# A change to a kernel

A Trainium2 kernel in Tile. Each change is traced through the code before it is run; then its result is given, and at the end why.

## The inputs

From the reference program:

~~~python
D_MODEL = 2048
BATCH = 1
SEQ = 256
DEPTH = 1
GRID_W = 64
NA_HEADS = 8
NA_HEAD_DIM = 128
NA_WIN_ROWS = 8
NA_WIN_COLS = 16
NA_WIDTH = NA_HEADS * NA_HEAD_DIM
MLA_HEADS = 8
MLA_Q_RANK = 512
MLA_KV_RANK = 512
MLA_NOPE_DIM = 128
MLA_ROPE_DIM = 64
MLA_V_DIM = 128
MLA_QK_DIM = MLA_NOPE_DIM + MLA_ROPE_DIM
MLA_WIDTH = MLA_HEADS * MLA_V_DIM
ROPE_THETA = 10000.0
Q_BLOCK = 128
D_FF = 5632
PL_DIM = 256
NORM_EPS = 1e-6
NEG_INF = -1e30
IN_SIZES = (NA_WIDTH, NA_WIDTH, NA_WIDTH, MLA_Q_RANK, MLA_KV_RANK, MLA_ROPE_DIM, D_MODEL, D_MODEL)
N_IN = NA_WIDTH * 3 + MLA_Q_RANK + MLA_KV_RANK + MLA_ROPE_DIM + 2 * D_MODEL
kernel_name = "hybrid_na2d_mla_macaron_encoder"
_first_inputs = setup_inputs
_narrow_inputs = setup_inputs
~~~

The reference program's inputs, by name, type and shape:

~~~text
x: float32 [1, 256, 2048]
p: float32 [1, 1, 256, 256]
ffn1_norm: float32 [1, 2048]
ffn1_w_gate: float32 [1, 2048, 5632]
ffn1_w_up: float32 [1, 2048, 5632]
ffn1_w_down: float32 [1, 5632, 2048]
mix_norm: float32 [1, 2048]
w_in: float32 [1, 2048, 8256]
q_a_norm: float32 [1, 512]
w_uq: float32 [1, 512, 1536]
kv_a_norm: float32 [1, 512]
w_ukv: float32 [1, 512, 2048]
na_rpb: float32 [1, 8, 15, 31]
w_branch_a: float32 [1, 1024, 2048]
w_branch_b: float32 [1, 1024, 2048]
w_out: float32 [1, 2048, 2048]
ffn2_norm: float32 [1, 2048]
ffn2_w_gate: float32 [1, 2048, 5632]
ffn2_w_up: float32 [1, 2048, 5632]
ffn2_w_down: float32 [1, 5632, 2048]
pl_norm: float32 [1, 2048]
w_pl: float32 [1, 256, 2048]
w_pl_gate: float32 [1, 2048, 2048]
final_norm: float32 [2048]
~~~

## The kernel

This version passes the check below.

~~~python
from contextlib import ExitStack
import concourse.bass as bass
import concourse.tile as tile
from concourse import mybir
from concourse._compat import with_exitstack
F32 = mybir.dt.float32
F32R = mybir.dt.float32r
I32 = mybir.dt.int32
AF = mybir.ActivationFunctionType
ALU = mybir.AluOpType
AX = mybir.AxisListType
P = 128
T = 256
D = 2048
FF = 5632
NC_FF = FF // 512
EPS = 1e-6
PARTS = ((0, 4), (4, 8), (8, 11))
SEVEN = {2, 4, 6}
MLA_SCALE = 192 ** -0.5
NA_SCALE = 128 ** -0.5
@with_exitstack
def encoder_kernel(ctx, tc, x, p, ffn1_norm, ffn1_w_gate, ffn1_w_up, ffn1_w_down, mix_norm, w_in,
                   q_a_norm, w_uq, kv_a_norm, w_ukv, na_rpb, w_branch_a, w_branch_b, w_out,
                   ffn2_norm, ffn2_w_gate, ffn2_w_up, ffn2_w_down, pl_norm, w_pl, w_pl_gate,
                   final_norm, rope_cos, rope_sin, out):
    nc = tc.nc
    ctx.enter_context(tc.manual_schedule())
    cst = ctx.enter_context(tc.tile_pool(name="cst", bufs=1))
    act = ctx.enter_context(tc.tile_pool(name="act", bufs=1))
    mem = ctx.enter_context(tc.tile_pool(name="mem", bufs=1))
    tmp = ctx.enter_context(tc.tile_pool(name="tmp", bufs=2))
    psum = ctx.enter_context(tc.tile_pool(name="psum", bufs=1, space=bass.MemoryType.PSUM))
    V, S, G, PE = nc.vector, nc.scalar, nc.gpsimd, nc.tensor
    count = [0]
    def nm(s):
        count[0] += 1
        return f"{s}_{count[0]}"
    XPLACE = [("X0", 0), ("X0", 1), ("X2", 0), ("X3", 0), ("X4", 0), ("X3", 1), ("X6", 0), ("X7", 0)]
    HPLACE = [("H0", 0), ("H0", 1), ("H1", 0), ("H4", 0), ("H2", 0), ("H4", 1), ("H3", 0), ("H5", 0)]
    SLOT = ["X6", "X7", "H0", "H1", "H2", "W4", "W5", "H3", "H4", "H5", "Z"]
    def piece(tag, shape, dt=F32):
        return mem.tile(shape, dt, tag=tag, name=nm(tag))
    def slot(i, shape, dt=F32):
        return piece(SLOT[i], shape, dt)
    seven_on = [False]
    turn = {"acc": 0, "side": 0, "raw": 0}
    def psum_tile(i):
        return psum.tile([P, 512], F32, tag=f"B{i}", name=nm(f"B{i}"))
    def bank():
        turn["side"] += 1
        if seven_on[0]:
            return psum_tile((1, 2, 0)[turn["side"] % 3])
        return psum_tile(4 + turn["side"] % 4)
    def acc_bank():
        turn["acc"] += 1
        return psum_tile((turn["acc"] - 1) % 4)
    def raw_piece(shape):
        turn["raw"] += 1
        return piece(f"R{turn['raw'] % 3}", shape)
    grans = []
    tasks = {}
    step = [0]
    free = [f"W{i}" for i in range(6)]
    def at(d, fn):
        tasks.setdefault(step[0] + d, []).append(fn)
    def split(hi, lo, r):
        S.copy(hi, r)
        V.tensor_tensor(out=lo, in0=r, in1=hi.bitcast(F32), op=ALU.subtract)
    def triple(o, x, hi, lo, start, stop):
        xh, xl = x
        PE.matmul(o, xl, hi, start=start, stop=False)
        PE.matmul(o, xh, hi, start=False, stop=False)
        PE.matmul(o, xh, lo, start=False, stop=stop)
    class Unit:
        def __init__(self, src, K, N, xop, evac, by_token=False, xtile=None):
            self.src, self.K, self.N, self.xop, self.evac, self.by_token = src, K, N, xop, evac, by_token
            self.xtile = xtile or (lambda kt, t: tuple(a[:, t * P:t * P + P] for a in xop(kt)))
            self.per = 1024 // N
            self.load = 2 * self.per if N == 512 else self.per
            self.raw = self.ps = None
            self.kept = []
            self.early = not grans
            if self.early:
                self.load = 2
            for k0 in range(0, K, self.per):
                grans.append(Granule(self, k0, min(self.per, K - k0)))
    class Granule:
        pool = 4
        def __init__(self, u, k0, nk):
            self.u, self.k0, self.nk = u, k0, nk
            self.apart = u.by_token and k0 // nk > 3
            self.need = 0 if self.apart else 1
            self.tags = []
        def conv(self):
            u, k0, nk = self.u, self.k0, self.nk
            if k0 % u.load == 0:
                n = min(u.load, u.K - k0)
                if u.early and k0 < 12:
                    if k0 % 4 == 0:
                        u.space = piece(f"H{k0 // 4}", [P, 4, u.N])
                    u.raw = u.space[:, k0 % 4:k0 % 4 + 2, :]
                else:
                    u.raw = raw_piece([P, n, u.N])
                nc.sync.dma_start(u.raw, u.src(k0, n))
            r = u.raw[:, k0 % u.load:k0 % u.load + nk, :]
            both = slot(k0 // nk, [P, 2, nk, u.N], F32R) if self.apart else \
                piece(self.tags[0], [P, 2, nk, u.N], F32R)
            self.hi, self.lo = both[:, 0], both[:, 1]
            split(self.hi, self.lo, r)
        def matmuls(self):
            u, k0, nk, hi, lo = self.u, self.k0, self.nk, self.hi, self.lo
            if k0 == 0:
                u.ps = [acc_bank() for _ in range(2 if u.N == 512 else 1)]
            ps = u.ps
            for k in range(nk):
                kt = k0 + k
                if u.N < 512:
                    xh, xl = u.xop(kt)
                    o = ps[0][0:u.N, 0:T]
                    PE.matmul(o, hi[:, k, :], xl, start=(kt == 0), stop=False)
                    PE.matmul(o, hi[:, k, :], xh, start=False, stop=False)
                    PE.matmul(o, lo[:, k, :], xh, start=False, stop=(kt == u.K - 1))
                    continue
                one = u.by_token and kt >= 4
                for t in range(1 if one else 2):
                    triple(ps[t], u.xtile(kt, t), hi[:, k, :], lo[:, k, :], kt == 0, kt == u.K - 1)
                if one:
                    u.kept.append((kt, hi[:, k, :], lo[:, k, :]))
            if k0 + nk == u.K:
                if not u.by_token:
                    u.evac(ps)
                    return
                u.evac(ps, 0)
                for kt, a, b in u.kept:
                    triple(ps[1], u.xtile(kt, 1), a, b, False, kt == u.K - 1)
                u.evac(ps, 1)
    def unit(*a, **k):
        Unit(*a, **k)
    class Block:
        def __init__(self, srcs, form, n, done):
            self.srcs, self.form, self.done = srcs, form, done
            self.q = {}
            self.begun = set()
            self.last = max(i for i in SEVEN if i < n)
            for i in range(n):
                if i in SEVEN:
                    grans.append(SevenA(self, i))
                    grans.append(SevenB(self, i))
                else:
                    grans.append(Plain(self, i, i == n - 1))
        def early(self):
            q = self.q
            self.u, self.v = tmps("t")
            self.w, self.c = tmps("pt")
            S.copy(self.u, q[1])
            V.tensor_tensor(out=self.w, in0=q[6], in1=self.u, op=ALU.add)
            V.tensor_tensor(out=self.v, in0=q[7], in1=self.w, op=ALU.add)
            V.tensor_tensor(out=self.c, in0=q[5], in1=self.v, op=ALU.subtract)
            V.tensor_tensor(out=self.w, in0=q[5], in1=self.w, op=ALU.subtract)
        def late(self):
            q = self.q
            def first():
                V.tensor_tensor(out=self.u, in0=q[2], in1=self.u, op=ALU.add)
                V.tensor_tensor(out=self.v, in0=q[4], in1=self.v, op=ALU.add)
            def rest():
                V.tensor_tensor(out=self.c, in0=q[8], in1=self.c, op=ALU.add)
                V.tensor_tensor(out=self.w, in0=q[3], in1=self.w, op=ALU.add)
                self.done(self.u, self.w, self.v, self.c)
            return first, rest
        def load(self, i, raw):
            for w in range(2):
                d = raw[:, 2 * w:2 * w + 2, :]
                nc.sync.dma_start(d if w == 0 else d[:, ::-1, :], self.srcs[w](2 * i, 2))
        def add(self, n, x, hi, lo, stop):
            if n not in self.q:
                self.q[n] = psum_tile({1: 0, 6: 1, 7: 2, 3: 3, 2: 4, 4: 5, 5: 6, 8: 7}[n])
            triple(self.q[n], x, hi, lo, n not in self.begun, stop)
            self.begun.add(n)
    class Pair:
        pool, need = 6, 2
        def __init__(self, blk, i, end=False):
            self.blk, self.i, self.end, self.tags = blk, i, end, []
        def hilo(self, n):
            self.hi = piece(self.tags[0], [P, n, 512], F32R)
            self.lo = piece(self.tags[1], [P, n, 512], F32R)
    raws = {}
    class Plain(Pair):
        def conv(self):
            raw = raw_piece([P, 4, 512])
            self.blk.load(self.i, raw)
            self.hilo(4)
            split(self.hi, self.lo, raw)
        def matmuls(self):
            b, hi, lo = self.blk, self.hi, self.lo
            seven_on[0] = True
            f = b.form(self.i)
            for n, ws, fs in ((2, (0, 1), (1, 2)), (4, (0, 1), (0, 3)), (8, (3, 2), (0, 3)), (3, (3, 2), (1, 2))):
                for k in range(2):
                    b.add(n, f(fs[k]), hi[:, ws[k], :], lo[:, ws[k], :], self.end and k == 1)
            if self.end:
                return b.late()
    class SevenA(Pair):
        def conv(self):
            raw = raw_piece([P, 4, 512])
            raws[id(self.blk), self.i] = raw
            self.blk.load(self.i, raw)
            self.hilo(3)
            split(self.hi, self.lo, raw[:, 0:3, :])
            V.tensor_tensor(out=raw[:, 0:4:3, :], in0=raw[:, 0:3:2, :],
                            in1=raw[:, 3:4, :].to_broadcast([P, 2, 512]), op=ALU.add)
            V.tensor_tensor(out=raw[:, 2, :], in0=raw[:, 0, :], in1=raw[:, 2, :], op=ALU.add)
            V.tensor_tensor(out=raw[:, 1, :], in0=raw[:, 2, :], in1=raw[:, 1, :], op=ALU.add)
        def matmuls(self):
            b, hi, lo = self.blk, self.hi, self.lo
            seven_on[0] = True
            f = b.form(self.i)
            for n, w, x in ((1, 0, 1), (2, 1, 2), (3, 2, 6)):
                b.add(n, f(x), hi[:, w, :], lo[:, w, :], n == 1 and self.i == b.last)
    class SevenB(Pair):
        def conv(self):
            raw = raws.pop((id(self.blk), self.i))
            self.hilo(4)
            split(self.hi[:, 0:4:3, :], self.lo[:, 0:4:3, :], raw[:, 0:4:3, :])
            split(self.hi[:, 1:3, :], self.lo[:, 1:3, :], raw[:, 1:3, :])
        def matmuls(self):
            b, hi, lo = self.blk, self.hi, self.lo
            f = b.form(self.i)
            for n, w, x in ((5, 0, 4), (7, 3, 7), (4, 1, 3), (6, 2, 5)):
                b.add(n, f(x), hi[:, w, :], lo[:, w, :], n in (5, 6, 7) and self.i == b.last)
            if self.i == b.last:
                at(1, b.early)
    def rows(w, c0, N=512):
        def src(k0, nk):
            return w[k0 * P:(k0 + nk) * P, c0:c0 + N].rearrange("(k p) n -> p k n", p=P)
        return src
    ident = cst.tile([P, P], F32, name="ident")
    G.memset(ident, 1.0)
    G.affine_select(out=ident, in_=ident, pattern=[[1, P]], compare_op=ALU.is_equal,
                    fill=0.0, base=0, channel_multiplier=-1)
    grow = cst.tile([72, P], F32, name="grow")
    warm = cst.tile([P, 1], F32, name="warm")
    S.activation(warm, ident[:, 0:1], AF.Sigmoid)
    h = act.tile([P, 2, D], F32, name="h")
    xr = x[0].rearrange("(t p) d -> p t d", p=P)
    nc.sync.dma_start(h[:, :, 0:256], xr[:, :, 0:256])
    off = 0
    gcol = {}
    for nme, g in (("ffn1", ffn1_norm), ("mix", mix_norm), ("ffn2", ffn2_norm), ("pl", pl_norm),
                   ("qa", q_a_norm), ("kva", kv_a_norm)):
        n = g.shape[-1] // P
        (S if off == 0 else G).dma_start(grow[off:off + n, :], g[0].rearrange("(k p) -> k p", p=P))
        gcol[nme] = off
        off += n
    cosT = cst.tile([P, 2, 32], F32, name="cosT")
    sinT = cst.tile([P, 2, 32], F32, name="sinT")
    G.dma_start(cosT, rope_cos.rearrange("(t p) d -> p t d", p=P))
    G.dma_start(sinT, rope_sin.rearrange("(t p) d -> p t d", p=P))
    gT = cst.tile([P, 72], F32, name="gT")
    def gains(a, b):
        gps = bank()
        PE.transpose(gps[:, 0:b], grow[0:b, :], ident[0:b, 0:b])
        V.tensor_copy(gT[:, a:b], gps[:, a:b])
    xT = {}
    def split_bank(ps, dst, j, gc):
        hi = dst[:, 0, 2 * j:2 * j + 2, :]
        lo = dst[:, 1, 2 * j:2 * j + 2, :]
        if gc is None:
            S.copy(hi, ps.rearrange("p (k t) -> p k t", k=2))
            V.tensor_tensor(out=lo, in0=ps.rearrange("p (k t) -> p k t", k=2), in1=hi.bitcast(F32), op=ALU.subtract)
            return
        for k in range(2):
            g = gT[:, gc + 2 * j + k:gc + 2 * j + k + 1]
            S.activation(hi[:, k, :], ps[:, k * T:k * T + T], AF.Copy, scale=g)
        for k in range(2):
            g = gT[:, gc + 2 * j + k:gc + 2 * j + k + 1]
            pk = ps[:, k * T:k * T + T]
            V.scalar_tensor_tensor(out=lo[:, k, :], in0=pk, scalar=g, in1=hi[:, k, :].bitcast(F32),
                                   op0=ALU.mult, op1=ALU.subtract)
    def transpose_chunk(srcs, dst, gc=None, js=(0, 1)):
        for j in js:
            ps = bank()
            for k in range(2):
                for t in range(2):
                    PE.transpose(ps[:, k * T + t * P:k * T + t * P + P],
                                 srcs[t][:, (2 * j + k) * P:(2 * j + k + 1) * P], ident)
            split_bank(ps, dst, j, gc)
    def new_xT(n, gname, js=(0, 1)):
        if 0 in js:
            xT[n] = piece(("X0", "X2", "X3", "X4")[n], [P, 2, 4, T], F32R)
        transpose_chunk([h[:, t, n * 512:n * 512 + 512] for t in range(2)], xT[n], gcol[gname] + 4 * n, js)
    forms = {}
    def sums(a, o):
        def both(out, x, y, op):
            V.tensor_tensor(out=out, in0=x, in1=y, op=op)
        both(o[:, 0, :], a[:, 0, :], a[:, 3, :], ALU.subtract)
        both(o[:, 3, :], a[:, 1, :], a[:, 0, :], ALU.subtract)
        both(o[:, 1, :], o[:, 0, :], a[:, 1, :], ALU.subtract)
        both(o[:, 2, :], a[:, 2, :], o[:, 1, :], ALU.add)
    def plain_tiles(src, i):
        ps = bank()
        for j, (k, t) in enumerate(((0, 1), (0, 0), (1, 0), (1, 1))):
            PE.transpose(ps[:, j * P:j * P + P], src(t, 2 * i + k), ident)
        return ps
    def h_tile(t, kt):
        return h[:, t, kt * P:kt * P + P]
    shared = {}
    def place(where, i):
        tag, half = where[i]
        if i in SEVEN:
            return piece(tag, [P, 2, 8, P], F32R)
        if half == 0:
            shared[tag] = piece(tag, [P, 2, 2, 4, P], F32R)
        return shared[tag][:, half]
    def scaled(o, ps, gc):
        if gc is None:
            S.copy(o, ps)
            return
        for k in range(2):
            S.activation(o[:, k * T:k * T + T], ps[:, k * T:k * T + T], AF.Copy, scale=gT[:, gc + k:gc + k + 1])
    def plain_form(f, ps, gc):
        hi, lo = [f[:, b, 0:4, :].rearrange("p a b -> p (a b)") for b in range(2)]
        scaled(hi, ps, gc)
        if gc is None:
            V.tensor_tensor(out=lo, in0=ps, in1=hi.bitcast(F32), op=ALU.subtract)
            return
        for k in range(2):
            c = slice(k * T, k * T + T)
            V.scalar_tensor_tensor(out=lo[:, c], in0=ps[:, c], scalar=gT[:, gc + k:gc + k + 1],
                                   in1=hi[:, c].bitcast(F32), op0=ALU.mult, op1=ALU.subtract)
    def make_form(where, i, j, src, gc=None):
        ps = plain_tiles(src, j)
        f = place(where, i)
        if i not in SEVEN:
            plain_form(f, ps, gc)
            return f
        z = piece("Z", [P, 8, P])
        scaled(z[:, 0:4, :].rearrange("p a b -> p (a b)"), ps, gc)
        sums(z[:, 0:4, :], z[:, 4:8, :])
        split(f[:, 0, 1:8], f[:, 1, 1:8], z[:, 1:8, :])
        return f
    def new_forms(n, gname):
        for i in (2 * n, 2 * n + 1):
            forms[i] = make_form(XPLACE, i, i, h_tile, gcol[gname] + 2 * i)
    zs = []
    def first_form(i):
        ps = plain_tiles(h_tile, i)
        f = forms[i] = place(XPLACE, i)
        if i not in SEVEN:
            plain_form(f, ps, 2 * i)
            return
        if not zs:
            zs.append(piece("Z", [P, 4, 4, P]))
        z = zs[0][:, i // 2]
        scaled(z.rearrange("p a b -> p (a b)"), ps, 2 * i)
        split(f[:, 0, 0:4], f[:, 1, 0:4], z)
    def more_form(i):
        e = tmp.tile([P, 4, P], F32, tag="pt", name=nm("e"))
        sums(zs[0][:, i // 2], e)
        at(1, lambda: split(forms[i][:, 0, 4:8], forms[i][:, 1, 4:8], e))
    def first_tile(kt, t):
        f = forms[kt // 2]
        n = ((1, 0), (2, 3))[kt % 2][t]
        return f[:, 0, n, :], f[:, 1, n, :]
    def form_of(table):
        def form(i):
            f = table[i]
            return lambda n: (f[:, 0, n, :], f[:, 1, n, :])
        return form
    def xop(kt):
        d = xT[kt // 4]
        return d[:, 0, kt % 4, :], d[:, 1, kt % 4, :]
    def square_sum(src, o):
        j = tmp.tile([P, 512], F32, tag="s", name=nm("sq"))
        S.activation(j, src, AF.Square, accum_out=o)
    def small(shape, dt=F32, tag=None):
        return cst.tile(shape, dt, tag=tag or nm("c"), name=nm("sm"))
    def rsqrt(z, n):
        k1 = small([P, n], I32, tag=f"rk1{n}")
        k2 = small([P, n], I32, tag=f"rk2{n}")
        zh = small([P, n], tag=f"rzh{n}")
        w = small([P, n], tag=f"rw{n}")
        V.tensor_scalar(out=k1, in0=z.bitcast(I32), scalar1=1, scalar2=None, op0=ALU.logical_shift_right)
        V.tensor_scalar(out=zh, in0=z, scalar1=-0.5, scalar2=None, op0=ALU.mult)
        V.tensor_scalar(out=k2, in0=k1, scalar1=-1.0, scalar2=float(0x5F3759DF), op0=ALU.mult, op1=ALU.add)
        y = k2.bitcast(F32)
        r = small([P, n])
        for k in range(3):
            yn = r if k == 2 else small([P, n], tag=f"ry{n}{k}")
            if n == 1:
                V.scalar_tensor_tensor(out=w, in0=zh, scalar=y, in1=y, op0=ALU.mult, op1=ALU.mult)
            else:
                V.tensor_tensor(out=w, in0=zh, in1=y, op=ALU.mult)
                V.tensor_tensor(out=w, in0=w, in1=y, op=ALU.mult)
            V.scalar_tensor_tensor(out=yn, in0=w, scalar=1.5, in1=y, op0=ALU.add, op1=ALU.mult)
            y = yn
        return r
    def rstd_of(ss, n):
        z = small([P, 2], tag="rz")
        V.tensor_scalar(out=z, in0=ss, scalar1=1.0 / n, scalar2=EPS, op0=ALU.mult, op1=ALU.add)
        return rsqrt(z, 2)
    stats = {}
    def stat_chunk(phase, n):
        if phase not in stats:
            stats[phase] = small([P, 2, 4])
        for t in range(2):
            square_sum(h[:, t, n * 512:n * 512 + 512], stats[phase][:, t, n:n + 1])
    rstd = {}
    def stat_done(phase):
        s2 = small([P, 2], tag="rs2")
        V.tensor_reduce(out=s2, in_=stats[phase], axis=AX.X, op=ALU.add)
        r = rstd[phase] = rstd_of(s2, D)
        if phase in ("ffn1", "ffn2"):
            half[phase] = small([P, 2])
            V.tensor_scalar(out=half[phase], in0=r, scalar1=0.5, scalar2=None, op0=ALU.mult)
    half = {}
    def next_stat(phase, n, d):
        def f():
            stat_chunk(phase, n)
            if n == 3:
                stat_done(phase)
        at(d, f)
    def next_norm(phase, n):
        at(1, lambda: new_forms(n, phase))
        next_stat(phase, n, 2)
    def tmps(tag):
        return [tmp.tile([P, 512], F32, tag=tag, name=nm(tag)) for _ in range(2)]
    def ffn(phase, wg, wu, wd, nxt):
        hidden = {}
        def hidden_forms(c, a, d):
            m = c % 4
            def tr(j):
                i = 2 * m + j
                hidden[i] = make_form(HPLACE, i, j, lambda t, kt: a[t][:, kt * P:kt * P + P])
            for j in range(2):
                at(d[j], lambda j=j: tr(j))
        def gated(c):
            def done(c11, c12, c21, c22):
                r, rh = rstd[phase], half[phase]
                s = tmps("s")
                for t, (g, u) in enumerate(((c11, c12), (c21, c22))):
                    S.activation(s[t], g, AF.Silu, scale=r[:, t:t + 1])
                    V.scalar_tensor_tensor(out=u, in0=u, scalar=rh[:, t:t + 1], in1=s[t],
                                           op0=ALU.mult, op1=ALU.mult)
                hidden_forms(c, [c12, c22], (1, 1))
            return done
        def added(n, final):
            def done(c11, c12, c21, c22):
                for k, t, o in ((n, 0, c11), (n, 1, c21), (n + 1, 0, c12), (n + 1, 1, c22)):
                    hs = h[:, t, k * 512:k * 512 + 512]
                    if final:
                        V.tensor_tensor(out=hs, in0=hs, in1=o, op=ALU.add)
                    else:
                        G.dma_start(hs, o, accum_op=ALU.add)
                if not final:
                    return
                if n == 0:
                    at(1, lambda: new_xT(0, nxt))
                    at(1, lambda: new_xT(1, nxt, (0,)))
                    at(2, lambda: new_xT(1, nxt, (1,)))
                    next_stat(nxt, 0, 2)
                    next_stat(nxt, 1, 3)
                else:
                    at(2, lambda: new_xT(2, nxt))
                    at(3, lambda: new_xT(3, nxt))
                    next_stat(nxt, 2, 4)
                    next_stat(nxt, 3, 5)
            return done
        hold = {}
        def gate_evac(ps):
            at(4, lambda: gate_late(ps))
        def gate_late(ps):
            r = rstd[phase]
            hold["a"] = tmps("t")
            for t in range(2):
                S.activation(hold["a"][t], ps[t], AF.Silu, scale=r[:, t:t + 1])
        def up_evac(ps):
            rh = half[phase]
            a = hold.pop("a")
            for t in range(2):
                V.scalar_tensor_tensor(out=a[t], in0=ps[t], scalar=rh[:, t:t + 1], in1=a[t],
                                       op0=ALU.mult, op1=ALU.mult)
            hidden_forms(0, a, (1, 2))
        for c0, c1 in PARTS:
            for c in range(c0, c1):
                if grans:
                    Block([rows(wg, c * 512), rows(wu, c * 512)], form_of(forms), 8, gated(c))
                else:
                    unit(rows(wg, 0), 16, 512, None, gate_evac, xtile=first_tile)
                    unit(rows(wu, 0), 16, 512, None, up_evac, xtile=first_tile)
            part = wd[c0 * 512:c1 * 512]
            for n in (0, 2):
                Block([rows(part, n * 512), rows(part, n * 512 + 512)], form_of(hidden), 2 * (c1 - c0),
                      added(n, c1 == NC_FF))
    def mixer():
        M = {}
        lat = {}
        def lat_evac(which, sl):
            def f(ps):
                r = rstd["mix"]
                z = tmps("t")
                ss = small([P, 2], tag="lss" + which)
                for t in range(2):
                    V.tensor_scalar(out=z[t], in0=ps[t], scalar1=r[:, t:t + 1], scalar2=None, op0=ALU.mult)
                def tr():
                    lat[which] = slot(sl, [P, 2, 4, T], F32R)
                    transpose_chunk(z, lat[which], gcol[which])
                    for t in range(2):
                        square_sum(z[t], ss[:, t:t + 1])
                    rstd[which] = rstd_of(ss, 512)
                at(1, tr)
            return f
        def lop(which):
            def f(kt):
                d = lat[which]
                return d[:, 0, kt, :], d[:, 1, kt, :]
            return f
        def rope(dst, src, t, heads, w1, w2):
            x1, x2 = src[:, :, 0:32], src[:, :, 32:64]
            c = cosT[:, t, :][:, None, :].to_broadcast([P, heads, 32])
            s = sinT[:, t, :][:, None, :].to_broadcast([P, heads, 32])
            V.tensor_tensor(out=dst[:, :, 0:32], in0=x1, in1=c, op=ALU.mult)
            V.tensor_tensor(out=w1, in0=x2, in1=s, op=ALU.mult)
            V.tensor_tensor(out=dst[:, :, 32:64], in0=x2, in1=c, op=ALU.mult)
            V.tensor_tensor(out=w2, in0=x1, in1=s, op=ALU.mult)
            V.tensor_tensor(out=dst[:, :, 0:32], in0=dst[:, :, 0:32], in1=w1, op=ALU.subtract)
            V.tensor_tensor(out=dst[:, :, 32:64], in0=dst[:, :, 32:64], in1=w2, op=ALU.add)
        def kr_evac(ps):
            krT = tmp.tile([64, T], F32, tag="s", name=nm("krT"))
            V.tensor_copy(krT, ps[0][0:64, 0:T])
            def tr1():
                r = rstd["mix"]
                b = bank()
                for t in range(2):
                    PE.transpose(b[:, t * 64:t * 64 + 64], krT[:, t * P:t * P + P], ident[0:64, 0:64])
                kr = []
                for t in range(2):
                    z = tmp.tile([P, 1, 64], F32, tag="s", name=nm("krz"))
                    V.tensor_scalar(out=z[:, 0, :], in0=b[:, t * 64:t * 64 + 64], scalar1=r[:, t:t + 1], scalar2=None,
                                    op0=ALU.mult)
                    o = tmp.tile([P, 2, 64], F32, tag="pt", name=nm("kro"))
                    w = small([P, 2, 32], tag="krw")
                    rope(o[:, 0:1, :], z, t, 1, w[:, 0:1, :], w[:, 1:2, :])
                    V.tensor_copy(o[:, 1, :], o[:, 0, :])
                    kr.append(o)
                def tr2():
                    M["qk_r"] = slot(6, [P, 6, T])
                    G.memset(M["qk_r"][64:128, 4, :], 0.0)
                    G.memset(M["qk_r"][0:64, 5, :], 0.0)
                    b2 = bank()
                    for t in range(2):
                        PE.transpose(b2[:, t * P:t * P + P], kr[t].rearrange("p a d -> p (a d)"), ident)
                    V.tensor_copy(M["qk_r"][0:64, 4, :], b2[0:64, 0:T])
                    V.tensor_copy(M["qk_r"][64:128, 5, :], b2[64:128, 0:T])
                at(2, tr2)
            at(1, tr1)
        def ukv_evac(u):
            def f(ps):
                if u == 0:
                    M["knv"] = [slot(2 + t, [P, 8, 256]) for t in range(2)]
                    M["knT"] = slot(4, [P, 8, T])
                for t in range(2):
                    o = M["knv"][t][:, 2 * u:2 * u + 2, :]
                    S.activation(o, ps[t].rearrange("p (a b) -> p a b", a=2), AF.Copy, scale=rstd["kva"][:, t:t + 1])
                def tr():
                    b = bank()
                    for j in range(2):
                        for t in range(2):
                            PE.transpose(b[:, j * T + t * P:j * T + t * P + P], M["knv"][t][:, 2 * u + j, 0:P], ident)
                    V.tensor_copy(M["knT"][:, 2 * u:2 * u + 2, :], b.rearrange("p (a b) -> p a b", a=2))
                at(1, tr)
            return f
        def uq_evac(u):
            def f(ps):
                if u == 0:
                    M["q"] = [slot(7 + t, [P, 1536]) for t in range(2)]
                    M["qnT"] = slot(5, [P, 8, T])
                for t in range(2):
                    S.activation(M["q"][t][:, u * 512:u * 512 + 512], ps[t], AF.Copy, scale=rstd["qa"][:, t:t + 1])
                if u == 2:
                    q3 = [q.rearrange("p (h d) -> p h d", d=192) for q in M["q"]]
                    def qn(j):
                        def g():
                            b = bank()
                            for k in range(2):
                                for t in range(2):
                                    PE.transpose(b[:, k * T + t * P:k * T + t * P + P], q3[t][:, 2 * j + k, 0:P], ident)
                            S.copy(M["qnT"][:, 2 * j:2 * j + 2, :], b.rearrange("p (a b) -> p a b", a=2))
                        return g
                    qr = []
                    def rp():
                        for t in range(2):
                            o = tmp.tile([P, 8, 64], F32, tag="s", name=nm("qro"))
                            w = tmp.tile([P, 2, 8, 32], F32, tag="pt", name=nm("qrw"))
                            rope(o, q3[t][:, :, P:192], t, 8, w[:, 0], w[:, 1])
                            qr.append(o)
                    def rt():
                        for j in range(2):
                            b = bank()
                            for k in range(2):
                                for t in range(2):
                                    v = qr[t].rearrange("p h d -> p (h d)")
                                    PE.transpose(b[:, k * T + t * P:k * T + t * P + P],
                                                 v[:, (2 * j + k) * P:(2 * j + k + 1) * P], ident)
                            V.tensor_copy(M["qk_r"][:, 2 * j:2 * j + 2, :], b.rearrange("p (a b) -> p a b", a=2))
                    at(1, rp)
                    for j in range(4):
                        at(1 + j, qn(j))
                    at(4, rt)
                    mla_attention(6)
            return f
        def softmax_pair(holder, key, kind):
            src = holder[key]
            v3 = src.rearrange("p (a b) -> p a b", a=2)
            mx = small([P, 2], tag="mx" + str(key))
            V.tensor_reduce(out=mx, in_=v3, axis=AX.X, op=ALU.max)
            nb = small([P, 2], tag="nb" + str(key))
            sc = MLA_SCALE if kind == "mla" else 1.0
            V.tensor_scalar(out=nb, in0=mx, scalar1=-sc, scalar2=None, op0=ALU.mult)
            def ex():
                sm = small([P, 2], tag="sm" + str(key))
                rc = small([P, 2], tag="rc" + str(key))
                pr = src if kind == "na" else tmp.tile([P, 512], F32, tag="s", name=nm("P"))
                for j in range(2):
                    S.activation(pr[:, j * T:j * T + T], src[:, j * T:j * T + T], AF.Exp, bias=nb[:, j:j + 1],
                                 scale=sc, accum_out=sm[:, j:j + 1])
                V.reciprocal(out=rc, in_=sm)
                for j in range(2):
                    V.tensor_scalar(out=pr[:, j * T:j * T + T], in0=pr[:, j * T:j * T + T], scalar1=rc[:, j:j + 1],
                                    scalar2=None, op0=ALU.mult)
                holder[key] = pr
            at(1, ex)
        def pv_steps(heads, holder, vsl, dst, reverse):
            pts = []
            def B():
                for j in range(2):
                    b = bank()
                    for kt in range(2):
                        for t in range(2):
                            PE.transpose(b[:, kt * T + t * P:kt * T + t * P + P],
                                         holder[t][:, j * T + kt * P:j * T + kt * P + P], ident)
                    pt = tmp.tile([P, 2, T], F32, tag="pt", name=nm("PT"))
                    if reverse:
                        V.tensor_copy(pt.rearrange("p k (a b) -> p (k a) b", b=64),
                                      b.rearrange("p (a b) -> p a b", b=64)[:, :, ::-1])
                    else:
                        S.copy(pt, b.rearrange("p (a b) -> p a b", a=2))
                    pts.append(pt)
            def C():
                b = bank()
                for j in range(2):
                    for kt in range(2):
                        PE.matmul(b[:, j * T:j * T + T], vsl(heads[j], kt), pts[j][:, kt, :],
                                  start=(kt == 0), stop=(kt == 1))
                b3 = b.rearrange("p (a b) -> p a b", a=2)
                sel = slice(heads[0], heads[1] + 1, heads[1] - heads[0])
                hi, lo = dst[0][:, sel, :], dst[1][:, sel, :]
                S.copy(hi, b3)
                V.tensor_tensor(out=lo, in0=b3, in1=hi.bitcast(F32), op=ALU.subtract)
            return B, C
        def mla_attention(d0):
            def start():
                M["ob"] = [slot(i, [P, 8, T], F32R) for i in range(2)]
            at(d0, start)
            def run(pair, d):
                holder = {}
                heads = [4 * (pair // 2) + pair % 2 + 2 * j for j in range(2)]
                def A(t):
                    def g():
                        b = bank()
                        c = slice(t * P, t * P + P)
                        for j in range(2):
                            hd = heads[j]
                            PE.matmul(b[:, j * T:j * T + T], M["qnT"][:, hd, c], M["knT"][:, hd, :], start=True, stop=False)
                            PE.matmul(b[:, j * T:j * T + T], M["qk_r"][:, hd // 2, c],
                                      M["qk_r"][:, 4 + hd % 2, :], start=False, stop=True)
                        holder[t] = b
                        softmax_pair(holder, t, "mla")
                    return g
                at(d, A(0))
                at(d + 1, A(1))
                def rest():
                    B, C = pv_steps(heads, holder, lambda hd, kt: M["knv"][kt][:, hd, P:256], M["ob"], False)
                    B()
                    at(1, C)
                at(d + 3, rest)
            for pair in range(4):
                run(pair, d0 + 5 * pair)
            def bias():
                M["bias"] = [slot(2 + t, [P, 8, 4, 64]) for t in range(2)]
                for r in range(4):
                    bt = M["bias"][r // 2][64 * (r % 2):64 * (r % 2) + 64]
                    for i in range(4):
                        G.dma_start(bt[:, :, i, :],
                                    bass.AP(tensor=na_rpb.tensor, offset=na_rpb.offset + (7 - r + i) * 31 + 15 - 63,
                                            ap=[[1, 64], [465, 8], [1, 64]]))
                for r in range(4):
                    q = M["bias"][r // 2][64 * (r % 2):64 * (r % 2) + 64].rearrange("p a i c -> p (a i) c")
                    G.affine_select(out=q[:, :, 0:48], in_=q[:, :, 0:48], pattern=[[0, 32], [1, 48]],
                                    compare_op=ALU.is_ge, fill=-1e30, base=-55, channel_multiplier=1)
                    G.affine_select(out=q[:, :, 16:64], in_=q[:, :, 16:64], pattern=[[0, 32], [-1, 48]],
                                    compare_op=ALU.is_ge, fill=-1e30, base=54, channel_multiplier=-1)
            at(d0 + 21, bias)
        def na_qk_evac(which, u, sl):
            def f(ps):
                r = rstd["mix"]
                if u == 0:
                    M[which] = slot(sl, [P, 8, T])
                z = tmps("t")
                for t in range(2):
                    V.tensor_scalar(out=z[t], in0=ps[t], scalar1=r[:, t:t + 1], scalar2=None, op0=ALU.mult)
                def tr():
                    for j in range(2):
                        b = bank()
                        for k in range(2):
                            for t in range(2):
                                PE.transpose(b[:, k * T + t * P:k * T + t * P + P],
                                             z[t][:, (2 * j + k) * P:(2 * j + k + 1) * P], ident)
                        o = M[which][:, 4 * u + 2 * j:4 * u + 2 * j + 2, :]
                        if which == "nq":
                            V.tensor_copy(o.rearrange("p h (a b) -> p (h a) b", b=64),
                                          b.rearrange("p (a b) -> p a b", b=64)[:, :, ::-1])
                        else:
                            S.copy(o, b.rearrange("p (a b) -> p a b", a=2))
                at(1, tr)
            return f
        def na_v_evac(u):
            def f(ps):
                if u == 0:
                    M["nv"] = slot(9, [P, 2, 1024])
                for t in range(2):
                    S.activation(M["nv"][:, t, u * 512:u * 512 + 512], ps[t], AF.Copy, scale=rstd["mix"][:, t:t + 1])
                if u == 1:
                    na_attention(10)
            return f
        def na_attention(d0):
            def start():
                M["oa"] = [slot(6, [P, 8, T], F32R), slot(10, [P, 8, T], F32R)]
            at(d0, start)
            def run(pair, d):
                holder = {}
                heads = [2 * pair, 2 * pair + 1]
                def A(t):
                    def g():
                        b = bank()
                        c = slice(t * P, t * P + P)
                        for j in range(2):
                            hd = 2 * pair + j
                            PE.matmul(b[:, j * T:j * T + T], M["nq"][:, hd, c], M["nk"][:, hd, :], start=True, stop=True)
                        s = tmp.tile([P, 512], F32, tag="s", name=nm("P"))
                        V.scalar_tensor_tensor(out=s, in0=b, scalar=NA_SCALE,
                                               in1=M["bias"][t][:, 2 * pair:2 * pair + 2].rearrange("p a i c -> p (a i c)"),
                                               op0=ALU.mult, op1=ALU.add)
                        holder[t] = s
                        softmax_pair(holder, t, "na")
                    return g
                at(d, A(0))
                at(d + 1, A(1))
                def rest():
                    B, C = pv_steps(heads, holder, lambda hd, kt: M["nv"][:, kt, hd * P:hd * P + P], M["oa"], True)
                    B()
                    at(1, C)
                at(d + 3, rest)
            for pair in range(4):
                run(pair, d0 + 5 * pair)
        def gb_evac(n):
            def f(ps):
                if n == 0:
                    M["sgb"] = [slot(4 + t, [P, D]) for t in range(2)]
                for t in range(2):
                    S.activation(M["sgb"][t][:, n * 512:n * 512 + 512], ps[t], AF.Sigmoid, scale=rstd["mix"][:, t:t + 1])
            return f
        hold = {}
        def ga_evac(n):
            def f(ps):
                hold["s"] = tmps("s")
                for t in range(2):
                    S.activation(hold["s"][t], ps[t], AF.Sigmoid, scale=rstd["mix"][:, t:t + 1])
            return f
        def ya_evac(n):
            def f(ps):
                hold["t"] = tmps("t")
                for t in range(2):
                    V.tensor_tensor(out=hold["t"][t], in0=ps[t], in1=hold["s"][t], op=ALU.mult)
            return f
        def yb_evac(n):
            def f(ps):
                a = hold["t"]
                w = tmps("s")
                for t in range(2):
                    V.tensor_tensor(out=w[t], in0=ps[t], in1=M["sgb"][t][:, n * 512:n * 512 + 512], op=ALU.mult)
                    V.tensor_tensor(out=a[t], in0=a[t], in1=w[t], op=ALU.add)
                def tr():
                    M[("m", n)] = slot([7, 8, 9, 2][n], [P, 2, 4, T], F32R)
                    transpose_chunk(a, M[("m", n)])
                at(1, tr)
            return f
        def oop(key):
            def f(kt):
                o = M[key]
                return o[0][:, kt, :], o[1][:, kt, :]
            return f
        def mop(kt):
            d = M[("m", kt // 4)]
            return d[:, 0, kt % 4, :], d[:, 1, kt % 4, :]
        def wout_evac(n):
            def f(ps):
                for t in range(2):
                    hs = h[:, t, n * 512:n * 512 + 512]
                    V.tensor_tensor(out=hs, in0=ps[t], in1=hs, op=ALU.add)
                next_norm("ffn2", n)
            return f
        wi = w_in[0]
        unit(rows(wi, 3584), 16, 512, xop, lat_evac("kva", 0))
        unit(rows(wi, 4096, 64), 16, 64, xop, kr_evac)
        unit(rows(wi, 3072), 16, 512, xop, lat_evac("qa", 1))
        for u in range(4):
            unit(rows(w_ukv[0], u * 512), 4, 512, lop("kva"), ukv_evac(u))
        for u in range(3):
            unit(rows(w_uq[0], u * 512), 4, 512, lop("qa"), uq_evac(u))
        for u in range(2):
            unit(rows(wi, u * 512), 16, 512, xop, na_qk_evac("nq", u, 7))
        for u in range(2):
            unit(rows(wi, 1024 + u * 512), 16, 512, xop, na_qk_evac("nk", u, 8))
        for u in range(2):
            unit(rows(wi, 2048 + u * 512), 16, 512, xop, na_v_evac(u))
        for n in range(4):
            unit(rows(wi, 6208 + n * 512), 16, 512, xop, gb_evac(n))
        for n in range(4):
            unit(rows(wi, 4160 + n * 512), 16, 512, xop, ga_evac(n))
            unit(rows(w_branch_a[0], n * 512), 8, 512, oop("oa"), ya_evac(n))
            unit(rows(w_branch_b[0], n * 512), 8, 512, oop("ob"), yb_evac(n))
        for n in range(4):
            unit(rows(w_out[0], n * 512), 16, 512, mop, wout_evac(n))
    def embedding():
        E = {}
        def start():
            E["p"] = slot(4, [P, 2, 256])
            G.dma_start(E["p"], p[0, 0].rearrange("(t p) d -> p t d", p=P))
            E["fg"] = slot(1, [P, D])
            G.dma_start(E["fg"], final_norm[None, :].to_broadcast([P, D]))
            E["hg"] = [slot(2 + t, [P, D]) for t in range(2)]
        def ptr():
            E["pT"] = slot(0, [P, 2, 2, T], F32R)
            b = bank()
            for k in range(2):
                for t in range(2):
                    PE.transpose(b[:, k * T + t * P:k * T + t * P + P], E["p"][:, t, k * P:k * P + P], ident)
            split_bank(b, E["pT"], 0, None)
        def gate_evac(n):
            def f(ps):
                E["s"] = tmps("s")
                for t in range(2):
                    S.activation(E["s"][t], ps[t], AF.Sigmoid, scale=rstd["pl"][:, t:t + 1])
            return f
        def gained(n, t):
            c = slice(n * 512, n * 512 + 512)
            V.tensor_tensor(out=E["hg"][t][:, c], in0=h[:, t, c], in1=E["fg"][:, c], op=ALU.mult)
        def pl_evac(n):
            def f(ps):
                a = tmps("t")
                c = slice(n * 512, n * 512 + 512)
                for t in range(2):
                    V.tensor_tensor(out=a[t], in0=ps[t], in1=E["s"][t], op=ALU.mult)
                def add():
                    for t in range(2):
                        hs = h[:, t, c]
                        V.tensor_tensor(out=hs, in0=hs, in1=a[t], op=ALU.add)
                def rest():
                    stat_chunk("fin", n)
                def gain():
                    for t in range(2):
                        gained(n, t)
                    if n == 2:
                        s3 = small([P, 2])
                        V.tensor_reduce(out=s3, in_=stats["fin"][:, :, 0:3], axis=AX.X, op=ALU.add)
                        E["s3"] = small([P, 2])
                        V.tensor_scalar(out=E["s3"], in0=s3, scalar1=D * EPS, scalar2=None, op0=ALU.add)
                at(1, add)
                at(2, rest)
                at(4, gain)
            return f
        def last_pl_evac(ps):
            last = slot(8, [P, 2, 512])
            E["t"] = [last[:, t, :] for t in range(2)]
            V.tensor_copy(E["t"][0], ps[0])
            S.copy(E["t"][1], ps[1])
        def last_gate_evac(ps, t):
            s = tmp.tile([P, 512], F32, tag="s", name=nm("s"))
            sq = tmp.tile([P, 512], F32, tag="pt", name=nm("sq"))
            a = E["t"][t]
            ss = small([P, 2])
            for i in range(2):
                c = slice(256 * i, 256 * i + 256)
                hs = h[:, t, 1536 + 256 * i:1536 + 256 * i + 256]
                if i == 0:
                    for b in range(2):
                        cb = slice(256 * b, 256 * b + 256)
                        S.activation(s[:, cb], ps[t][:, cb], AF.Sigmoid, scale=rstd["pl"][:, t:t + 1])
                V.tensor_tensor(out=a[:, c], in0=a[:, c], in1=s[:, c], op=ALU.mult)
                V.tensor_tensor(out=hs, in0=hs, in1=a[:, c], op=ALU.add)
                S.activation(sq[:, c], hs, AF.Square, accum_out=ss[:, i:i + 1])
            z = small([P, 1])
            V.tensor_tensor(out=z, in0=ss[:, 0:1], in1=ss[:, 1:2], op=ALU.add)
            V.tensor_scalar(out=z, in0=z, scalar1=E["s3"][:, t:t + 1], scalar2=1.0 / D, op0=ALU.add, op1=ALU.mult)
            r = rsqrt(z, 1)
            hg = E["hg"][t]
            o = out[0, t * P:t * P + P, :]
            for i in range(4):
                c = slice(512 * i, 512 * i + 512)
                if i == 3:
                    V.scalar_tensor_tensor(out=hg[:, c], in0=h[:, t, c], scalar=r, in1=E["fg"][:, c],
                                           op0=ALU.mult, op1=ALU.mult)
                elif i == 1:
                    S.activation(hg[:, c], hg[:, c], AF.Copy, scale=r)
                else:
                    V.tensor_scalar(out=hg[:, c], in0=hg[:, c], scalar1=r, scalar2=None, op0=ALU.mult)
                nc.sync.dma_start(o[:, c], hg[:, c])
        def pop(kt):
            return E["pT"][:, 0, kt, :], E["pT"][:, 1, kt, :]
        E["start"], E["ptr"] = start, ptr
        for n in range(4):
            if n < 3:
                unit(rows(w_pl_gate[0], n * 512), 16, 512, xop, gate_evac(n))
            if n == 2:
                unit(rows(w_pl[0], 1536), 2, 512, pop, last_pl_evac)
            if n < 3:
                unit(rows(w_pl[0], n * 512), 2, 512, pop, pl_evac(n))
        unit(rows(w_pl_gate[0], 1536), 16, 512, xop, last_gate_evac, by_token=True)
        return E
    ffn("ffn1", ffn1_w_gate[0], ffn1_w_up[0], ffn1_w_down[0], "mix")
    mixer()
    ffn("ffn2", ffn2_w_gate[0], ffn2_w_up[0], ffn2_w_down[0], "pl")
    first_pl = len(grans)
    E = embedding()
    tasks.setdefault(first_pl, []).append(E["start"])
    tasks.setdefault(first_pl + 4, []).append(E["ptr"])
    todo = [0]
    def convert():
        while todo[0] < len(grans):
            e = grans[todo[0]]
            if e.need:
                can = [w for w in free if int(w[1]) < e.pool]
                if len(can) < e.need:
                    return
                e.tags = can[:e.need]
                for w in e.tags:
                    free.remove(w)
            elif todo[0] > step[0] + 3:
                return
            e.conv()
            todo[0] += 1
            if step[0] < 0:
                return
    idle = bank()
    for _ in range(18):
        PE.transpose(idle[:, 0:P], ident, ident)
    gains(0, 16)
    step[0] = -1
    first_form(0)
    for _ in range(14):
        PE.transpose(idle[:, 0:P], ident, ident)
    for a, b in ((256, 512), (512, 1024), (1024, 1536)):
        convert()
        nc.sync.dma_start(h[:, :, a:b], xr[:, :, a:b])
        if a == 256:
            first_form(1)
    def late_stat(n):
        def f():
            stat_chunk("ffn1", n)
            if n == 3:
                stat_done("ffn1")
        return f
    for i in range(2, 8):
        tasks.setdefault(i - 2, []).append(lambda i=i: first_form(i))
    for n in range(4):
        tasks.setdefault(6 + n, []).append(late_stat(n))
    for i in SEVEN:
        tasks.setdefault(4 + i, []).append(lambda i=i: more_form(i))
    tasks.setdefault(14, []).append(lambda: gains(16, 72))
    for g, e in enumerate(grans):
        step[0] = g
        ends = isinstance(e, Plain) and e.end
        if g > 5 and not ends:
            convert()
        if g == 0:
            nc.sync.dma_start(h[:, :, 1536:2048], xr[:, :, 1536:2048])
        seven_on[0] = isinstance(e, Pair)
        more = e.matmuls()
        if ends:
            for fn in tasks.pop(g, []):
                fn()
            more[0]()
            convert()
            more[1]()
        for fn in tasks.pop(g, []):
            fn()
        if g <= 5:
            convert()
        free.extend(e.tags)
    assert not tasks, sorted(tasks)
_INS = ['x', 'p', 'ffn1_norm', 'ffn1_w_gate', 'ffn1_w_up', 'ffn1_w_down', 'mix_norm', 'w_in',
        'q_a_norm', 'w_uq', 'kv_a_norm', 'w_ukv', 'na_rpb', 'w_branch_a', 'w_branch_b', 'w_out',
        'ffn2_norm', 'ffn2_w_gate', 'ffn2_w_up', 'ffn2_w_down', 'pl_norm', 'w_pl', 'w_pl_gate',
        'final_norm']
_OUTS = [((1, 256, 2048), 'float32')]
def _rope_tables(np):
    pos = np.arange(256, dtype=np.float32)
    inv = (1.0 / (np.float32(10000.0) ** (np.arange(0, 64, 2, dtype=np.float32) / np.float32(64)))).astype(np.float32)
    ang = pos[:, None] * inv[None, :]
    return np.cos(ang).astype(np.float32), np.sin(ang).astype(np.float32)
def kernel(**inputs):
    import numpy as _np
    import concourse.bacc as _bacc
    import concourse.tile as _tile
    from concourse import mybir as _mybir
    from concourse.bass_utils import run_bass_kernel_spmd as _run
    nc = _bacc.Bacc("TRN2", target_bir_lowering=False, num_devices=1)
    arrays, args = {}, []
    data = [(name, _np.ascontiguousarray(inputs[name])) for name in _INS]
    cos, sin = _rope_tables(_np)
    data += [("rope_cos", cos), ("rope_sin", sin)]
    for name, a in data:
        arrays[f"in_{name}_dram"] = a
        args.append(nc.dram_tensor(f"in_{name}_dram", a.shape, _mybir.dt.from_np(a.dtype), kind="ExternalInput").ap())
    for i, (shape, dtype) in enumerate(_OUTS):
        dt = _mybir.dt.from_np(_np.dtype(dtype))
        args.append(nc.dram_tensor(f"out_{i}_dram", shape, dt, kind="ExternalOutput").ap())
    with _tile.TileContext(nc) as tc:
        encoder_kernel(tc, *args)
    r = _run(nc, [arrays], core_ids=[0])
    return r.results[0]["out_0_dram"]
~~~

## The check

Each version is built for the chip and then run in the instruction-level simulator with its race detector on. The run must end, and the outputs must be finite and agree with the reference within bounds. A version can fail by a data race, a semaphore race, a deadlock, NaN or inf, wrong values, a read of memory that it has not written, or a refusal by the build. The simulator fills memory that was never written with NaN and refuses most reads of bytes that still belong to an earlier tile. Tile gives a tile its slot at its first write; tiles of one tag take their slots in the order in which the code first writes them, while other ready work may be reordered; a deadlock over slots is found when the kernel is built. The race detector takes semaphore waits and drains, with what follows from them, as order. Queue order serves between TensorE's matmuls and transposes, except in the row-tile case below; on another engine it does not order a compute instruction's write after an earlier compute instruction's read, whatever the distance. It also counts as data races, when nothing orders them, two engines on one PSUM bank and 32-partition quadrant, reads included; two matmuls from different row tiles of one tiling mode into one bank and quadrant; and two Pool instructions in which different Q7 cores both read or both write the same 16 partitions, the cores being counted from each operand's start partition. A wait on an engine's compute instruction covers its earlier compute instructions. Most reads of SBUF or PSUM bytes last written under another tensor's name are refused, padding included.

## Change 1, to the kernel above

~~~diff
--- before.py
+++ after.py
@@ -163,9 +163,9 @@
             def first():
                 V.tensor_tensor(out=self.u, in0=q[2], in1=self.u, op=ALU.add)
                 V.tensor_tensor(out=self.v, in0=q[4], in1=self.v, op=ALU.add)
-            def rest():
                 V.tensor_tensor(out=self.c, in0=q[8], in1=self.c, op=ALU.add)
                 V.tensor_tensor(out=self.w, in0=q[3], in1=self.w, op=ALU.add)
+            def rest():
                 self.done(self.u, self.w, self.v, self.c)
             return first, rest
         def load(self, i, raw):
@@ -199,6 +199,7 @@
                 for k in range(2):
                     b.add(n, f(fs[k]), hi[:, ws[k], :], lo[:, ws[k], :], self.end and k == 1)
             if self.end:
+                turn["acc"] = 0
                 return b.late()
     class SevenA(Pair):
         def conv(self):
@@ -337,10 +338,10 @@
         z = piece("Z", [P, 8, P])
         scaled(z[:, 0:4, :].rearrange("p a b -> p (a b)"), ps, gc)
         sums(z[:, 0:4, :], z[:, 4:8, :])
-        split(f[:, 0, 1:8], f[:, 1, 1:8], z[:, 1:8, :])
+        at(1, lambda: split(f[:, 0, 1:8], f[:, 1, 1:8], z[:, 1:8, :]))
         return f
     def new_forms(n, gname):
-        for i in (2 * n, 2 * n + 1):
+        for i in sorted((2 * n, 2 * n + 1), key=lambda i: i in SEVEN):
             forms[i] = make_form(XPLACE, i, i, h_tile, gcol[gname] + 2 * i)
     zs = []
     def first_form(i):
@@ -432,7 +433,7 @@
             def tr(j):
                 i = 2 * m + j
                 hidden[i] = make_form(HPLACE, i, j, lambda t, kt: a[t][:, kt * P:kt * P + P])
-            for j in range(2):
+            for j in sorted((0, 1), key=lambda j: 2 * m + j in SEVEN):
                 at(d[j], lambda j=j: tr(j))
         def gated(c):
             def done(c11, c12, c21, c22):
@@ -458,8 +459,8 @@
                     at(1, lambda: new_xT(0, nxt))
                     at(1, lambda: new_xT(1, nxt, (0,)))
                     at(2, lambda: new_xT(1, nxt, (1,)))
-                    next_stat(nxt, 0, 2)
-                    next_stat(nxt, 1, 3)
+                    next_stat(nxt, 0, 5)
+                    next_stat(nxt, 1, 6)
                 else:
                     at(2, lambda: new_xT(2, nxt))
                     at(3, lambda: new_xT(3, nxt))
~~~

### Trace

1. Hunks in order.
 - `late`: the adds into `self.c` (from q[8], B7) and `self.w` (from q[3], B3) move from `rest` to `first`.
 - `Plain.matmuls`: `turn["acc"] = 0` when a Block ends, so the next unit takes B0, B1.
 - `make_form`: for indices in SEVEN the split from tag Z into X2/X4/X6 or H1/H2/H3 moves to `at(1, ...)`.
 - `new_forms` and `hidden_forms`: the plain index goes first, then the SEVEN one.
 - `added`: statistics of chunks 0 and 1 move from offsets 2, 3 to 5, 6.

2. Moved adds: are their operands complete? At an end step, `tasks.pop(g, [])` runs before `more[0]()`. The last SevenB did `at(1, b.early)`, and the final Plain follows it directly (i=6B then 7; for six forms 4B then 5). So `early` has written u, v, w, c. The final Plain's matmuls, traced earlier in the same step, closed q[2], q[4], q[8], q[3]. Each add has one PSUM input. `rest` still calls `done` after them.

3. Accumulator reset: can B0 still be owned at the next unit? A Block maps q1:B0, q6:B1, q7:B2, q3:B3. All are read by `early` or `first` before the next unit's first matmul in program order. Before the mixer the counter was 4 (two units of two banks), so B0 was next already. The mixer's `kr` unit makes it odd; before the embedding it now becomes 0. There gate0 takes B0,B1, pl0 B2,B3, gate2 B0,B1, last pl B2,B3, pl2 B0,B1, last gate B2,B3; each evacuation is traced at its unit's end. Side banks are 4 to 7 there. No held tile is crossed.

4. Deferred split: does a matmul read the form before it is written? A step's matmuls run before its tasks, so a form made at s+1 is written at s+2 and is usable from s+3. Hidden forms of c=3: Block ends at g, `tr` at g+1, split at g+2. The down Block runs i=0 at g+1, i=1 at g+2, 2A g+3, 2B g+4, 3 g+5, 4A g+6, 4B g+7, 5 g+8, 6A g+9. Form 6 is read at g+9. For c=10, m=2, form 4 is split at g+2 and read at g+6. Form 2 belongs to c=1, 5 or 9, at least one Block earlier. Form 0 and form 1 are plain and not deferred.

5. X forms: `wout_evac(3)` at s gives `new_forms(3)` at s+1 and the split at s+2; ffn2's first Block begins at s+1 and reads form 6 at s+9. Forms 2 and 4 are made after the w_out units n=1 and n=2, eight or more steps earlier. Closed.

6. Tag Z has one slot. Could a second Z tile's first write precede the old tile's deferred read, a slot cycle? Each pair of indices holds at most one SEVEN member. Successive makers are a Block (11 steps) or a unit (8 steps) apart, against one step of delay. The prologue's `zs[0]` is last read by `more_form(6)` at step 10; the first hidden Z comes after Block c=1. `slot(10, ...)` for `oa` lies far from both ffn phases. The lambda captures the call's own f and z.

7. Delayed first write of f: who held the tag? X2 and X4 held xT, last read by the ga units; X6 held `ob`, read by branch b. H1 to H3 held old hidden forms, or slots such as `sgb` and `m`, whose readers precede ffn2's hidden forms. No later tile of these tags is created between s+1 and s+2. In f, index 0 is never written for SEVEN, and SevenA reads 1, 2, 6, SevenB 4, 7, 3, 5: all within 1:8.

8. Sorting: do shared halves survive? Index 3 creates X3/H4 half 0 in an earlier pair than index 5, which takes half 1; 0 comes before 1 since neither is in SEVEN. `d[j]` is (1,1) for Blocks, and c=0 sorts unchanged. Each pair still takes two side banks, before SevenA at g+3 claims B0 to B2.

9. Statistics: n=0 ends at g, the next down Block of six forms ends at g+8. Chunks 0, 1 are squared at g+5, g+6; chunk 3 and `stat_done` come at g+13. The sum sees all four. h columns 0:1024 have no writer in between; "s" tiles are short-lived. First consumer is the unit evacuation at g+16.

10. `assert not tasks`: the deferred splits land at s+2 and are popped.

11. The riskiest access is the matmul reading a deferred form; the order of grans (form 6 at g+9, split at g+2) closes it. No fault is found, so a pass is forecast.

Verdict before the run: it passes the check (chance of passing: 94 in 100).

### Result

The version passed the check. It also gave the right result on a Trainium2 chip.

## Why change 1 passed

A near version deadlocked:

~~~text
DeadlockException: Deadlock detected!
Tile H0_367_2445 (needed by I-2446, InstTensorCopy from kernel.py::318) is waiting for a slot of tag 'H0' of pool 'mem' (bufs=1); all of that tag's slots are held by H0_89_604.
Tile R0_382_2550 (needed by I-2551, InstDMACopy from kernel.py::174) is waiting for a slot of tag 'R0' of pool 'mem' (bufs=1); all of that tag's slots are held by R0_358_2395.
If the tiles on a line above must be live at the same time, raise bufs= for their tag or give some of them another tag.
  line 1030, in kernel: with _tile.TileContext(nc) as tc:
~~~

From that version to this one:

~~~diff
--- before.py
+++ after.py
@@ -342,5 +342,5 @@
         return f
     def new_forms(n, gname):
-        for i in (2 * n + 1, 2 * n):
+        for i in sorted((2 * n, 2 * n + 1), key=lambda i: i in SEVEN):
             forms[i] = make_form(XPLACE, i, i, h_tile, gcol[gname] + 2 * i)
     zs = []
@@ -434,5 +434,5 @@
                 i = 2 * m + j
                 hidden[i] = make_form(HPLACE, i, j, lambda t, kt: a[t][:, kt * P:kt * P + P])
-            for j in (1, 0):
+            for j in sorted((0, 1), key=lambda j: 2 * m + j in SEVEN):
                 at(d[j], lambda j=j: tr(j))
         def gated(c):
~~~

The weak spot is the sort, since `place` allocates a shared tile only under `if half == 0:`; half 1 returns `shared[tag][:, half]`. H0 carries indices 0 and 1. The key `2 * m + j in SEVEN` is False for both, so the stable sort keeps 0 first: a new H0 tile is made, then index 1 takes its second half. H4 (indices 3, 5) is shared across successive m, so reordering within a pair cannot invert it; X0 and X3 follow the same pattern.

The near version used `for j in (1, 0):`. With c=0 the delays (1, 2) still ran `tr(0)` first. At the next m=0, c=4, both delays are 1, so index 1 went into the old H0 tile and index 0 then asked for a new one. The down Block's Plain 0 matmuls need the new tile and stand before the Plain 1 matmuls that read the old one, while H0 has one slot. That matches `H0_367_2445` waiting on `H0_89_604`; the c=4 attribution is likely. The R0 wait is likely the weight loads stalled behind it. `(2 * n + 1, 2 * n)` has the same fault on X0 at n=0, not named by the message. The deciding rule comes from the code plus Tile's slot rule. Moving the split is safe: form 6, written at g+2, is first read at g+9.

The trace in hindsight. Step 8 decided it: 0 stays before 1, and index 3 makes its tile in an earlier pair than 5. Steps 4 to 6 close the deferred split, with form 6 read at g+9 and Z reused at least 8 steps later. One clause of step 8 is false: "SevenA at g+3 claims B0 to B2". SevenA adds n = 1, 2, 3, so of those banks it claims only B0; B1 and B2 (n = 6, 7) are claimed by SevenB at g+4. Nothing else depended on it. The pass settles the slot order, the bank reset and the later statistics for the checker, and the chip result was right too.

To carry over. When reordering calls that allocate tiles, check whether one call creates a shared tile and another only takes a part of it. The creator must still run first in every pair, or the taker writes into the previous tile and a one-slot tag can deadlock.
